# A change to a kernel

A Trainium2 kernel in raw Bass. Each change is traced through the code before it is run; then its result is given, and at the end why.

## The inputs

From the reference program:

~~~python
D_MODEL = 2048
BATCH = 1
SEQ = 256
DEPTH = 2
Q_BLOCK = 128
ROPE_THETA = 500000.0
ROPE_FRACTION_DENOM = 4
NORM_EPS = 1e-6
A_HEADS = 4
A_QK_DIM = 64
A_V_DIM = 128
B_HEADS = 4
B_HEAD_DIM = 128
IDX_HEADS = 8
IDX_DIM = 64
IDX_TOPK_MAX = 256
C_HEADS = 8
C_NOPE_DIM = 128
C_ROPE_DIM = 64
C_QK_DIM = C_NOPE_DIM + C_ROPE_DIM
C_V_DIM = 128
C_KV_RANK = 512
N_BRANCHES = 3
A_OUT = A_HEADS * A_V_DIM
B_OUT = B_HEADS * B_HEAD_DIM
C_OUT = C_HEADS * C_V_DIM
MIX_WIDTH = A_OUT + B_OUT + C_OUT
IN_WIDTHS = (
    A_HEADS * 2 * A_QK_DIM,
    A_HEADS * 2 * A_QK_DIM,
    A_OUT,
    B_HEADS * B_HEAD_DIM,
    B_HEAD_DIM,
    B_HEAD_DIM,
    IDX_HEADS * IDX_DIM,
    IDX_DIM,
    IDX_HEADS,
    C_HEADS * C_QK_DIM,
    C_KV_RANK,
    C_ROPE_DIM,
    N_BRANCHES * D_MODEL,
)
IN_WIDTH = sum(IN_WIDTHS)
D_FF = ((8 * D_MODEL + 3 * 256 - 1) // (3 * 256)) * 256
kernel_name = 'hybrid_gated_diff_dsa_mla_block'
_drawn_inputs = setup_inputs
def setup_inputs(seed: int = 0) -> dict:
    key = jax.random.key(seed)
    ks = jax.random.split(key, 20)
    def nrm(k, shape, scale):
        return jax.random.normal(k, shape, jnp.float32) * scale
    def gain(k, n):
        return 1.0 + 0.02 * jax.random.normal(k, (DEPTH, n), jnp.float32)
    return {
        'x': nrm(ks[0], (BATCH, SEQ, D_MODEL), 1.0),
        'attn_norm': gain(ks[1], D_MODEL),
        'w_in': nrm(ks[2], (DEPTH, D_MODEL, IN_WIDTH), D_MODEL ** -0.5),
        'a_q_norm': gain(ks[3], A_QK_DIM),
        'a_k_norm': gain(ks[4], A_QK_DIM),
        'a_lambda': nrm(ks[5], (DEPTH, 4, A_QK_DIM), 0.1),
        'a_sub_norm': gain(ks[6], A_V_DIM),
        'b_q_norm': gain(ks[7], B_HEAD_DIM),
        'b_k_norm': gain(ks[8], B_HEAD_DIM),
        'idx_k_norm': gain(ks[9], IDX_DIM),
        'c_q_norm': gain(ks[10], C_QK_DIM),
        'c_kv_norm': gain(ks[11], C_KV_RANK),
        'w_kv_b': nrm(ks[12], (DEPTH, C_KV_RANK, C_HEADS * (C_NOPE_DIM + C_V_DIM)), C_KV_RANK ** -0.5),
        'c_k_norm': gain(ks[13], C_QK_DIM),
        'w_branch': nrm(ks[14], (DEPTH, MIX_WIDTH, D_MODEL), MIX_WIDTH ** -0.5),
        'w_out': nrm(ks[15], (DEPTH, D_MODEL, D_MODEL), D_MODEL ** -0.5),
        'ffn_norm': gain(ks[16], D_MODEL),
        'w_gate_up': nrm(ks[17], (DEPTH, D_MODEL, 2 * D_FF), D_MODEL ** -0.5),
        'w_down': nrm(ks[18], (DEPTH, D_FF, D_MODEL), D_FF ** -0.5),
    }
def setup_inputs(seed=0):
    import zlib
    import numpy as np
    out = dict(_drawn_inputs(seed))
    spreads = {}
    factors = {'attn_norm': 3.419,
     'a_q_norm': 8.0,
     'a_k_norm': 8.0,
     'a_sub_norm': 7.711,
     'b_q_norm': 8.0,
     'b_k_norm': 8.0,
     'idx_k_norm': 6.831,
     'c_q_norm': 8.0,
     'c_kv_norm': 8.0,
     'c_k_norm': 8.0,
     'ffn_norm': 2.701}
    for name, (base, spread) in spreads.items():
        noise = np.random.default_rng([zlib.crc32(name.encode()), seed]).standard_normal(out[name].shape)
        drawn = base * np.exp(spread * noise) if base else spread * noise
        out[name] = __import__('jax').numpy.asarray(drawn.astype(out[name].dtype))
    for name, factor in factors.items():
        out[name] = (out[name] * factor).astype(out[name].dtype)
    return out
~~~

## The kernel

This version passes the check below. Parts that the changes do not touch are left out, as marked.

~~~python
import math
from contextlib import ExitStack, contextmanager
import numpy as np
import concourse.bass as bass
from concourse import mybir
from concourse.alu_op_type import AluOpType as ALU
F32 = mybir.dt.float32
F32R = mybir.dt.float32r
ACT = mybir.ActivationFunctionType
AX = mybir.AxisListType.X
ds = bass.ds
P = 128
SEQ, D, DEPTH = 256, 2048, 2
NT = SEQ // P
KT = D // P
A_HEADS, A_QK, A_V = 4, 64, 128
B_HEADS, B_DIM = 4, 128
I_HEADS, I_DIM = 8, 64
C_HEADS, C_NOPE, C_ROPE, C_V, C_RANK = 8, 128, 64, 128, 512
C_QK = C_NOPE + C_ROPE
# ... lines 21 to 23 left out
D_FF = ((8 * D + 3 * 256 - 1) // (3 * 256)) * 256
W_COLS = [2 * A_HEADS * A_QK, 2 * A_HEADS * A_QK, A_HEADS * A_V, B_HEADS * B_DIM, B_DIM, B_DIM,
          I_HEADS * I_DIM, I_DIM, I_HEADS, C_HEADS * C_QK, C_RANK, C_ROPE]
AQ, AK, AV, BQ, BK, BV, IQ, IK, IW, CQ, CKV, CKR, GATES = [sum(W_COLS[:n]) for n in range(len(W_COLS) + 1)]
N = 512
KU = 2
RING = 4
UB = 8
PROJ1, PROJ2 = 6, 4
STUB = GATES - (PROJ1 + PROJ2 - 1) * N
NG = 3 * D // N
NC = D // N
NF = D_FF // N
B_A = PROJ1 + PROJ2
# ... lines 38 to 45 left out
G_A, G_KV, G_C, ACT_GROUPS = B_A, B_A + A_HEADS, B_A + A_HEADS + NC, B_A + NG + NC
# ... lines 47 to 50 left out
KEYS = 3 * P
# ... lines 52 to 55 left out
ROPE_AT = {"a": 0, "b": 2 * ROT["a"], "c": 2 * (ROT["a"] + ROT["b"])}
# ... lines 57 to 69 left out
class Steps:
    def __init__(self, eng, sem, mark):
        self.eng, self.sem, self.mark, self.base, self.n = eng, sem, mark, 0, 0
    def hold(self):
        self.eng.sem_inc(self.mark, 1)
    def __call__(self, ins, wait=True):
        self.n += 1
        ins.then_inc(self.sem, 1)
        if wait:
            self.eng.wait_ge(self.sem, self.base + self.n)
    @contextmanager
    def turn(self, i, count, stride):
        base, n = self.base, self.n
        self.base, self.n = base + n + i * stride, 0
        yield
        assert 0 < self.n < stride, (self.n, stride)
        self.eng.sem_inc(self.sem, stride - self.n)
        self.base, self.n = base, n + count * stride
def hybrid_trunk(nc, x, attn_norm, w_in, a_q_norm, a_k_norm, a_lambda, a_sub_norm, b_q_norm, b_k_norm,
# ... lines 89 to 93 left out
    with ExitStack() as ctx:
        def sb(name, shape, dt=F32):
            return ctx.enter_context(nc.sbuf_tensor(name, shape, dt))
        def sem(name):
            return ctx.enter_context(nc.semaphore(name))
        acc = ctx.enter_context(nc.psum_tensor("acc", [P, 8, 512], F32))
        xs = sb("xs", [P, NT, D])
        opa = [sb("opa_hi", [P, KT, SEQ], F32R), sb("opa_lo", [P, KT, SEQ], F32R)]
        opb = [sb("opb_hi", [P, KT, SEQ], F32R), sb("opb_lo", [P, KT, SEQ], F32R)]
# ... lines 103 to 105 left out
        arena = sb("arena", [P, NT * (GATES + C_HEADS * (C_NOPE + C_V))])
        nat = sb("nat", [P, NT, N])
        tmp = sb("tmp", [P, 1024])
# ... lines 109 to 112 left out
        ident = sb("ident", [P, P])
        causal = sb("causal", [P, KEYS])
        gcol = sb("gcol", [P, 72])
        gnow = sb("gnow", [P, 2 * KT + 4])
# ... lines 117 to 130 left out
        proj = arena[:, 0:NT * GATES].rearrange("p (t n) -> p t n", t=NT)
        kv = arena[:, NT * GATES:].rearrange("p (t h n) -> p t h n", t=NT, h=C_HEADS)
        kv_rows = arena[:, NT * GATES:].rearrange("p (t n) -> p t n", t=NT)
        gates = arena[:, A_HEADS * A_V:A_HEADS * A_V + 13 * NT * N].rearrange("p (k n) -> p k n", n=NT * N)
# ... lines 135 to 141 stand in the diff
        qk_n, k_r, q_r = part(0, 512), part(512, SEQ), (part(768, SEQ), part(1536, SEQ))
        iq_t, bq_t, ik_t = part(1024, SEQ), part(1280, SEQ), part(1536, SEQ)
        ik_rows = part(1792, NT * P).rearrange("p (t n) -> p t n", t=NT)
        rope_q = part(2048, 2 * NT * C_ROPE).rearrange("p (f t n) -> p f t n", f=2, t=NT)
        qr_all = proj[:, :, IQ:IQ + C_HEADS * C_ROPE]
# ... lines 147 to 152 stand in the diff
        sg = part(1024, NT * N).rearrange("p (t n) -> p t n", t=NT)
        gg = part(2048, NT * N).rearrange("p (t n) -> p t n", t=NT)
        raw_landed = [sem(f"raw_landed{s}") for s in range(RING)]
        hi_ready, unit_done = sem("hi_ready"), sem("unit_done")
        lo_ready = sem("lo_ready")
        act_emptied, dve_emptied = sem("act_emptied"), sem("dve_emptied")
        attn_landed, const_landed, gains_landed = sem("attn_landed"), sem("const_landed"), sem("gains_landed")
        stored = [sem(f"stored{j}") for j in range(NC)]
        x_ready = [sem(f"x_ready{j}") for j in range(NC)]
        rope_landed = sem("rope_landed")
        half_t, half_hi, half_lo, gcol_out = sem("half_t"), sem("half_hi"), sem("half_lo"), sem("gcol_out")
        zeros_ready, top_rows, top_added = sem("zeros_ready"), sem("top_rows"), sem("top_added")
        pool_const, gcol_t, gains_free = sem("pool_const"), sem("gcol_t"), sem("gains_free")
        dve_step, dve_mark = sem("dve_step"), sem("dve_mark")
        var_ready, root_ready = sem("var_ready"), sem("root_ready")
        rx_ready, rs_ready = sem("rx_ready"), sem("rs_ready")
        gnow_ready = sem("gnow_ready")
        x_t, x_hi, x_lo = sem("x_t"), sem("x_hi"), sem("x_lo")
        m_rows, m_t, m_hi, m_lo = sem("m_rows"), sem("m_t"), sem("m_hi"), sem("m_lo")
        ckv_t, ckv_hi, ckv_lo = sem("ckv_t"), sem("ckv_hi"), sem("ckv_lo")
        ao_rows, ao_t, ao_hi, ao_lo = sem("ao_rows"), sem("ao_t"), sem("ao_hi"), sem("ao_lo")
        i_staged, i_t, i_sb, i_scored, i_relu, i_summed = (sem("i_staged"), sem("i_t"), sem("i_sb"),
                                                           sem("i_scored"), sem("i_relu"), sem("i_summed"))
        lam_dots, lam_exp = sem("lam_dots"), sem("lam_exp")
        head = {h: {n: sem(f"{h}_{n}") for n in ("staged", "qk_t", "qk_sb", "scored", "maxed", "exped", "p_ready",
                                                  "p_t", "p_sb", "o_done", "o_hi", "o_out")} for h in "abc"}
# ... lines 179 to 184 stand in the diff
        r_kv = rs[:, 72:74]
        block = ctx.enter_context(nc.Block())
        def units(l, blk):
            return l * (BLOCKS * UB) + blk * UB
        def lo_count(n, m):
            return n + (m + 1 + RING)
        def bank(pair, t=None, n=N):
            return acc[:, 2 * pair:2 * pair + 2, 0:n] if t is None else acc[:, 2 * pair + t, 0:n]
        @block.sync
        def _(sp):
# ... lines 195 to 261 left out
            for j in range(NC - 1):
                sp.wait_ge(x_ready[j], 16 * (DEPTH + 1))
                sp.dma_start(out_rows[:, :, j * N:(j + 1) * N], xs[:, :, j * N:(j + 1) * N]).then_inc(stored[j], 16)
            for t in range(NT):
                sp.wait_ge(top_added if t == 0 else x_ready[NC - 1], 1 if t == 0 else 16 * (DEPTH + 1))
# ... lines 267 to 270 left out
        def _(pool):
            pool.memset(ident[:, :], 0.0).then_inc(pool_const, 1)
            pool.memset(causal[:, :], 0.0).then_inc(pool_const, 1)
            pool.sem_inc(lo_ready, RING)
            pool.wait_ge(pool_const, 2)
            pool.affine_select(out=ident[:, :], in_=ident[:, :], compare_op=ALU.not_equal, fill=1.0, base=0,
                               pattern=[[-1, P]], channel_multiplier=1).then_inc(pool_const, 1)
            for b in (0, 2):
# ... lines 279 to 284 stand in the diff
                s = m % RING
                pe.wait_ge(hi_ready, n + (m + 1))
                for k in range(KU):
# ... lines 288 to 292 left out
                for k in range(KU):
                    for t in range(NT):
                        mm = pe.matmul(bank(pair, t, width), op[0][:, kt + k, t * P:(t + 1) * P], w_lo[:, s, k, 0:width],
                                       start=False, stop=(last and k == KU - 1))
                mm.then_inc(unit_done, 1)
            def last_unit(n, m, op, kt, pair, width=N):
# ... lines 299 to 301 left out
                for t in range(NT):
# ... lines 303 to 306 left out
                    for k in range(KU):
                        mm = pe.matmul(bank(pair, t, width), op[0][:, kt + k, t * P:(t + 1) * P], w_lo[:, s, k, 0:width],
                                       start=False, stop=(k == KU - 1))
                    mm.then_inc(unit_done if t else top_rows, 1)
            def whole(n, m0, op, pair, after, width=N, need=None):
                for m in range(UB):
                    if need:
                        need(m)
                    unit(n, m0 + m, op, KU * m, pair, m == 0, m == UB - 1, width)
                    if m in after:
                        after[m]()
            def rows_to_cols(b0, rows, tiles=4):
                for k in range(tiles):
                    for t in range(NT):
                        at = k * SEQ + t * P
                        mm = pe.transpose(acc[:, b0 + at // 512, at % 512:at % 512 + P],
                                          rows[:, t, k * P:(k + 1) * P], ident[:, :])
                return mm
            def scores(out, q, k, done):
                for j in range(len(q)):
                    pe.matmul(out[:, 0:P], q[j][:, 0:P], k[j][:, 0:P], start=(j == 0), stop=(j == len(q) - 1))
                for j in range(len(q)):
                    mm = pe.matmul(out[:, P:KEYS], q[j][:, P:SEQ], k[j], start=(j == 0), stop=(j == len(q) - 1))
                if done is not None:
                    mm.then_inc(done, 1)
            def probs_t(b, e, done):
                for j in range(3):
                    mm = pe.transpose(acc[:, b, j * P:(j + 1) * P], e[:, j * P:(j + 1) * P], ident[:, :])
                mm.then_inc(done, 1)
            def out_t(b, v, pt, done):
                pe.matmul(acc[:, b, 0:SEQ], v[:, 0], pt[:, 0:SEQ], start=True, stop=False)
                pe.matmul(acc[:, b, P:SEQ], v[:, 1], pt[:, SEQ:KEYS], start=False, stop=True).then_inc(done, 1)
# ... lines 339 to 341 left out
            pe.sem_inc(unit_done, RING)
# ... lines 343 to 346 left out
            pe.transpose(acc[:, 7, 0:DEPTH * KT], small[0:DEPTH * KT, 0:P],
                         ident[0:DEPTH * KT, 0:DEPTH * KT]).then_inc(gcol_t, 1)
            def other_norms():
                pe.wait_ge(const_landed, 16 * 2)
                pe.wait_ge(gnow_ready, 1)
                pe.transpose(acc[:, 7, 0:72], small[0:72, 0:P], ident[0:72, 0:72]).then_inc(gcol_t, 1)
            def first_half(half):
                for k in (0, 1) if half == 0 else (2, 3):
                    for t in range(NT):
                        at = k * SEQ + t * P
                        mm = pe.transpose(acc[:, 4 + at // 512, at % 512:at % 512 + P], xs[:, t, k * P:(k + 1) * P], ident[:, :])
                mm.then_inc(half_t if half == 0 else x_t, 1)
            def first_x_cols(l, j):
                pe.wait_ge(x_ready[j], l * 16 + 16)
                rows_to_cols(2 * j, xs[:, :, j * N:(j + 1) * N]).then_inc(x_t, 1)
            for l in range(DEPTH):
# ... lines 363 to 383 left out
                for e in range(2):
                    pe.wait_ge(act_emptied, l * ACT_GROUPS + (e + 1))
                    whole(units(l, 0), e * UB, opa, e, rest if e == 0 else {}, N, need_x if e == 0 else None)
                with pe.Fori(1, PROJ1 // 2) as i:
                    n = pe.snap(units(l, 0) + i * (2 * UB))
                    g = pe.snap(l * ACT_GROUPS + i * 2)
                    for e in range(2):
                        pe.wait_ge(act_emptied, g + (e + 1))
                        whole(n, e * UB, opa, e, {}, N)
                for i in range(PROJ2 // 2):
                    n = units(l, PROJ1 + i * 2)
                    g = l * ACT_GROUPS + PROJ1 + i * 2
# ... lines 396 to 409 stand in the diff
                                    pe.transpose(acc[:, 4, SEQ + t * P:SEQ + (t + 1) * P], ik_rows[:, t], ident[:, :])
                                    pe.transpose(acc[:, 5, t * P:(t + 1) * P], proj[:, t, BK:BK + P], ident[:, :])
                            at = IQ + (i * 2 + e) * P
                            for t in range(NT):
                                mm = pe.transpose(acc[:, 4, t * P:(t + 1) * P], proj[:, t, at:at + P], ident[:, :])
                            mm.then_inc(i_t, 1)
                        def pair_scores():
                            pe.wait_ge(i_sb, h + (e + 1))
                            for m in range(2):
# ... lines 419 to 425 stand in the diff
                    n = units(l, B_A + i * 2)
                    g = l * ACT_GROUPS + G_A + i * 2
# ... lines 428 to 446 stand in the diff
                            probs_t(4, e_sb[:, 0], A["p_t"])
                        def a_out():
                            pe.wait_ge(A["p_sb"], h + (e + 1))
                            pe.wait_ge(A["o_out"], h + (e + 1))
                            pt = p_t[:, 0]
                            at = AV + (i * 2 + e) * A_V
                            v_rows = proj[:, :, at:at + A_V]
                            pe.matmul(acc[:, 7, 0:P], pt[:, 0:P], v_rows[:, 0], start=True, stop=True)
# ... lines 455 to 464 stand in the diff
                        unit(n, 2 * j + u, opb, KU * u, j % 2, u == 0, u == 1)
                B, C = head["b"], head["c"]
                for i in range(C_HEADS // 2):
                    n = units(l, B_C + i * 2)
                    g = l * ACT_GROUPS + G_C + i * 2
                    h = l * C_HEADS + i * 2
                    hb = l * B_HEADS + i
                    for e in range(2):
                        pe.wait_ge(act_emptied, g + (e + 1))
                        hc = i * 2 + e
                        def c_t():
                            pe.wait_ge(C["staged"], h + (e + 1))
                            for t in range(NT):
# ... lines 478 to 483 left out
                                mm = pe.transpose(acc[:, 4, SEQ + t * P:SEQ + (t + 1) * P], kv[:, t, hc, 0:C_NOPE],
                                                  ident[:, :])
                            mm.then_inc(C["qk_t"], 1)
                        def c_scores():
                            pe.wait_ge(C["qk_sb"], h + (e + 1))
# ... lines 489 to 496 left out
                        def b_t():
                            at = BQ + i * B_DIM
                            for t in range(NT):
                                mm = pe.transpose(acc[:, 5, t * P:(t + 1) * P], proj[:, t, at:at + B_DIM], ident[:, :])
                            mm.then_inc(B["qk_t"], 1)
                        def b_scores():
                            pe.wait_ge(B["qk_sb"], hb + 1)
# ... lines 504 to 515 left out
                def branches(n, j, after):
                    for r, (pair, k0, us) in enumerate(((0, 4, (0, 1)), (3, 8, (2, 3, 4, 5)), (1, 0, (6, 7)))):
                        pe.wait_ge(dve_emptied, l * DVE_GROUPS + j * 3 + (r + 1))
                        if after is first_chunk:
                            if r == 0:
                                pe.wait_ge(act_emptied, l * ACT_GROUPS + (ACT_GROUPS - 1 + 2))
                                pe.wait_ge(B["o_out"], (l + 1) * B_HEADS + 1)
                            if r == 2:
                                pe.wait_ge(act_emptied, (l + 1) * ACT_GROUPS + 2)
# ... lines 525 to 603 left out
        def _(act):
            def copy(out, in_, scale=1.0):
                return act.activation(out, in_, ACT.Copy, scale=scale)
# ... lines 607 to 611 left out
            def through(n, nq, m0, after, units_=UB):
                for m in range(UB):
                    if m < units_:
                        hi(n, nq, m0 + m + RING)
                    if m in after:
                        after[m](n)
# ... lines 618 to 627 left out
            def split_hi(value, t_sem, dst, b0, gain, h_sem):
                act.wait_ge(t_sem, value)
                src = acc[:, b0:b0 + 2, :].rearrange("p b (k s) -> p (b k) s", s=SEQ)
                if gain is None:
                    copy(dst, src).then_inc(h_sem, 1)
                    return
                for k in range(4):
                    ins = copy(dst[:, k], src[:, k], gain[:, k:k + 1])
                ins.then_inc(h_sem, 1)
            row = 0
            for g in (attn_norm, ffn_norm, c_kv_norm):
                rows = g.rearrange("l (k p) -> (l k) p", p=P)
# ... lines 640 to 643 left out
            act.sem_inc(m_lo, 1)
            act.sem_inc(h_sb, 1)
            copy(root_sb[:, 47:48], ident[:, 0:1])
            for l in range(DEPTH):
# ... lines 648 to 652 left out
                if l == 0:
                    src = acc[:, 4:6, :].rearrange("p b (k s) -> p (b k) s", s=SEQ)
                    act.wait_ge(half_t, 1)
                    copy(opa[0][:, 0], src[:, 0], gnow[:, 0:1])
                    copy(opa[0][:, 1], src[:, 1], gnow[:, 1:2]).then_inc(half_hi, 1)
# ... lines 658 to 660 left out
                    copy(opa[0][:, 3], src[:, 3], gnow[:, 3:4]).then_inc(x_hi, 1)
                    hi(n, nq, 1)
                    src = acc[:, 2:4, :].rearrange("p b (k s) -> p (b k) s", s=SEQ)
                    act.wait_ge(x_t, 2)
                    copy(opa[0][:, 4], src[:, 0], gnow[:, 4:5])
                    copy(opa[0][:, 5], src[:, 1], gnow[:, 5:6]).then_inc(half_hi, 1)
                    copy(opa[0][:, 6], src[:, 2], gnow[:, 6:7])
                    copy(opa[0][:, 7], src[:, 3], gnow[:, 7:8]).then_inc(x_hi, 1)
# ... lines 669 to 681 left out
                def leave_proj(n, m, pair, col, width=N):
# ... lines 683 to 686 left out
                    ins.then_inc(act_emptied, 1)
# ... lines 688 to 696 left out
                for i in range(PROJ2 // 2):
                    n, nq = bases(l, PROJ1 + i * 2)
                    h = l * PROJ2 + i * 2
                    for e in range(2):
                        def pair_sb(n):
                            act.wait_ge(i_t, h + (e + 1))
                            if h + e == l * PROJ2:
                                copy(ik_t, acc[:, 4, SEQ:2 * SEQ])
                                copy(bk_t[:, :], acc[:, 5, 0:SEQ])
                            copy(iq_t, acc[:, 4, 0:SEQ]).then_inc(i_sb, 1)
                        def pair_relu(n):
                            act.wait_ge(i_scored, h + (e + 1))
                            act.wait_ge(i_summed, h + (e + 1))
                            act.activation(s_sb, acc[:, 6:8, 0:KEYS], ACT.Relu).then_inc(i_relu, 1)
# ... lines 711 to 719 stand in the diff
                    done(n, m)
                    act.wait_ge(gate_saved, saved)
                    for t in range(NT):
                        ins = copy(nat[:, t], bank(e, t), rx[:, t:t + 1])
                    ins.then_inc(act_emptied, 1)
                    act.wait_ge(act_emptied, value)
                    act.dma_start(gate_store[ds(chunk, 1)].rearrange("a p n -> p (a n)"),
                                  nat.rearrange("p t n -> p (t n)")).then_inc(gate_saved, 16)
                def exps(S, value, maps):
                    act.wait_ge(S["maxed"], value)
                    for m in maps:
                        for t, (a, b) in enumerate(SEG):
                            ins = act.activation(e_sb[:, m, a:b], s_sb[:, m, a:b], ACT.Exp, bias=nmax[:, m, t:t + 1],
                                                 accum_out=sums[:, m, t:t + 1])
                    ins.then_inc(S["exped"], 1)
                A, B, C = head["a"], head["b"], head["c"]
                for i in range(A_HEADS // 2):
# ... lines 737 to 745 stand in the diff
                        def a_o(n):
                            act.wait_ge(A["o_done"], h + (e + 1))
                            copy(proj[:, :, ds(AQ + i * (2 * A_V) + e * A_V, A_V)],
                                 acc[:, 7, 0:SEQ].rearrange("p (t n) -> p t n", t=NT)).then_inc(A["o_out"], 1)
                        def leave(n):
                            save_gate(n, e * UB + 7, e, l * ACT_GROUPS + i * 2 + (2 + G_A + e + 1),
                                      l * NG + i * 2 + e, l * (NG * 16) + i * 32 + (16 * e + 16))
# ... lines 753 to 759 stand in the diff
                    j = m // 2
                    done(n, m)
                    copy(kv_rows[:, :, j * N:(j + 1) * N], bank(j % 2)).then_inc(act_emptied, 1)
                through(n, nq, 0, {m: (lambda n, m=m: leave_kv(m)) for m in (1, 3, 5, 7)} |
                        {6: lambda n: root(l * ROOTS + 3, stats[:, 0:34], root_sb[:, 0:34])})
                for i in range(C_HEADS // 2):
# ... lines 766 to 768 left out
                    for e in range(2):
                        def c_qk_sb(n):
                            act.wait_ge(C["qk_t"], h + (e + 1))
# ... lines 772 to 776 left out
                            copy(qk_n, acc[:, 4, :]).then_inc(C["qk_sb"], 1)
                        def c_exps(n):
                            exps(C, h + (e + 1), (0,))
                        def b_sb(n):
                            if e == 0:
                                act.wait_ge(B["qk_t"], hb + 1)
                                copy(bq_t[:, :], acc[:, 5, 0:SEQ]).then_inc(B["qk_sb"], 1)
                            else:
                                act.wait_ge(B["p_t"], hb + 1)
                                copy(p_t[:, 1], acc[:, 5, 0:KEYS]).then_inc(B["p_sb"], 1)
                        def c_p_sb(n):
# ... lines 788 to 791 left out
                            copy(p_t[:, 0, SEQ:KEYS], acc[:, 4, SEQ:KEYS], r_kv[:, 1:2]).then_inc(C["p_sb"], 1)
# ... lines 793 to 865 left out
                def x_hi_of(j):
                    split_hi(l * (2 * NC) + (NC + j + 1), x_t, opb[0][:, 4 * j:4 * j + 4], 4,
                             gnow[:, KT + 4 * j:KT + 4 * j + 4], x_hi)
# ... lines 869 to 872 left out
                def sigmoids(n, m, value):
                    done(n, m)
                    act.wait_ge(dve_emptied, value)
# ... lines 876 to 891 stand in the diff
                def first_sig(n):
                    act.wait_ge(rx_ready, l * 2 + 2)
                    sigmoids(n, UB - 1, l * DVE_GROUPS + (CREDIT + V_FF))
                through(n, nq, 0, {1: lambda n: x_hi_of(NC - 1), 4: first_ffn, 7: first_sig})
# ... lines 896 to 914 stand in the diff
                        through(n, nq, e * UB, {1: lambda n: jit(l * NF + i * 2 + (e + 4), i * 2 + (e + 2), e)})
                n, nq = bases(l, BLOCKS - 2)
                through(n, nq, 0, {1: lambda n: jit(l * NF + (NF + 1), NF - 1, 0)})
# ... lines 918 to 920 left out
        def _(dve):
            step = Steps(dve, dve_step, dve_mark)
            def wait(s, v):
                dve.wait_ge(s, v)
# ... lines 925 to 927 left out
                return ap.unsqueeze(3).to_broadcast([P, ap.shape[1], ap.shape[2], n])
            def over(ap, h):
                return ap.unsqueeze(2).to_broadcast([P, ap.shape[1], h, ap.shape[2]])
            def gain(at, d, h):
# ... lines 932 to 937 stand in the diff
                step(tt(v, src, src, ALU.mult))
                step(dve.tensor_reduce(dst, v, AX, ALU.add))
            def rope(X, h, rot, at):
                half = rot // 2
                ta = tmp[:, 0:NT * h * rot].rearrange("p (t h d) -> p t h d", t=NT, h=h)
                tb = tmp[:, 512:512 + NT * h * rot].rearrange("p (t h d) -> p t h d", t=NT, h=h)
                cc, ss = rope_sb[:, :, at:at + rot], rope_sb[:, :, at + rot:at + 2 * rot]
# ... lines 945 to 950 left out
            def reciprocal_roots(value, a, b, out, ready):
                v, r, y, z = stats[:, a:b], root_sb[:, a:b], tmp[:, 0:b - a], tmp[:, 64:64 + b - a]
                wait(root_ready, value)
# ... lines 954 to 963 left out
            def row_factors(l, which, value):
                step(dve.tensor_reduce(stats[:, 0:NT], xsq[:, :, :], AX, ALU.add))
                mean(0, NT, D).then_inc(var_ready, 1)
                wait(var_ready, value)
                reciprocal_roots(value, 0, NT, rx[:, 2 * which:2 * which + 2], rx_ready)
                wait(rx_ready, l * 2 + which + 1)
            def split_lo(value, h_sem, hi_, lo_, b0, gain_, l_sem):
                wait(h_sem, value)
                src = acc[:, b0:b0 + 2, :].rearrange("p b (k s) -> p (b k) s", s=SEQ)
                if gain_ is None:
                    tt(lo_, src, hi_.bitcast(F32), ALU.subtract).then_inc(l_sem, 1)
                    return
                for k in range(4):
                    ins = dve.scalar_tensor_tensor(lo_[:, k], src[:, k], gain_[:, k:k + 1], hi_[:, k].bitcast(F32),
                                                   ALU.mult, ALU.subtract)
                ins.then_inc(l_sem, 1)
            def softmax_in(S, value, b0, maps, scale, mask):
                m0, m1 = maps[0], maps[-1] + 1
                k = m1 - m0
                wait(S["scored"], value)
# ... lines 984 to 990 left out
            def softmax_out(S, value, m):
                wait(S["exped"], value)
# ... lines 993 to 998 left out
            def lo(n, m):
                s = m % RING
                wait(hi_ready, n + (m + 1))
                tt(w_lo[:, s], raw[:, s], w_hi[:, s].bitcast(F32), ALU.subtract).then_inc(lo_ready, 1)
            def through(n, m0, after, units_=UB, before={}):
                for m in range(UB):
                    for f in before.get(m, ()):
                        f()
                    if m < units_:
                        lo(n, m0 + m + RING)
                    for f in after.get(m, ()):
                        f()
# ... lines 1011 to 1038 left out
            for l in range(DEPTH):
                A, B, C = head["a"], head["b"], head["c"]
# ... lines 1041 to 1050 left out
                if l == 0:
                    for j, b0 in ((0, 4), (1, 2)):
                        src = acc[:, b0:b0 + 2, :].rearrange("p b (k s) -> p (b k) s", s=SEQ)
# ... lines 1054 to 1085 left out
                def latent_tables():
                    half, at = C_ROPE // 2, ROPE_AT["c"]
# ... lines 1088 to 1095 left out
                def projected(block):
                    wait(act_emptied, l * ACT_GROUPS + (2 + block + 1))
# ... lines 1098 to 1147 left out
                for i in range(PROJ2):
# ... lines 1149 to 1153 left out
                    def norm_b():
                        b1 = heads(proj[:, :, ds(BQ + i * B_DIM, B_DIM)], 1)
                        normed(b1, 1, B_DIM, r_bq[:, :, ds(i, 1)], gain(GBQ, B_DIM, 1), ROT["b"], ROPE_AT["b"])
                    def pair_sums():
                        wait(i_relu, l * PROJ2 + i + 1)
                        for m in range(2):
                            for t, (a, b) in enumerate(SEG):
                                ins = dve.scalar_tensor_tensor(score_i[:, a:b], s_sb[:, m, a:b],
                                                               iws[:, t, ds(i * 2 + m, 1)], score_i[:, a:b],
                                                               ALU.mult, ALU.add)
                                if (m, t) != (1, 1):
# ... lines 1165 to 1181 stand in the diff
                step(tt(lam[:, 4:5], lam[:, 2:3], lam[:, 3:4], ALU.subtract))
                step(dve.tensor_scalar(lam[:, 5:6], lam[:, 4:5], laminit[:, ds(l, 1), 0:1].rearrange("p a b -> p (a b)"),
                                       None, ALU.add))
                s_cq = stats[:, 0:16].rearrange("p (t h) -> p t h", t=NT)
# ... lines 1186 to 1188 left out
                def ao_squares(i):
                    wait(A["o_out"], l * A_HEADS + i + 2)
                    squares(heads(proj[:, :, AQ + i * A_V:AQ + (i + 1) * A_V], 1), s_ao[:, :, i:i + 1])
# ... lines 1192 to 1194 left out
                for i in range(A_HEADS):
                    h = l * A_HEADS + i
                    n = units(l, B_A + i)
                    def cq_squares():
                        at = CQ + i * (2 * C_QK)
                        squares(heads(proj[:, :, at:at + 2 * C_QK], 2), s_cq[:, :, i * 2:i * 2 + 2])
                    def q_rope():
                        half, at = C_ROPE // 2, CQ + i * (2 * C_QK)
# ... lines 1203 to 1210 left out
                    def q_zeros():
# ... lines 1212 to 1216 left out
                    def a_probs():
                        wait(A["exped"], h + 1)
# ... lines 1219 to 1227 left out
                        ins.then_inc(A["p_ready"], 1)
                    def take_8():
                        step.hold()
                        for t, (a, b) in enumerate(SEG):
                            step(dve.max(top8[:, t], score_i[:, a:b]), t == 1)
                        step.hold()
                        for t, (a, b) in enumerate(SEG):
                            step(dve.match_replace(score_i[:, a:b], top8[:, t], score_i[:, a:b], TAKEN), t == 1)
# ... lines 1236 to 1242 stand in the diff
                def means():
                    step(mean(0, 16, C_QK), False)
                    step(mean(16, 24, A_V), False)
                    step(mean(24, 26, C_RANK))
                    step(dve.reciprocal(stats[:, 44:46], stats[:, 24:26]))
                def k_squares(j):
                    wait(act_emptied, l * ACT_GROUPS + (2 + G_KV + j + 1))
# ... lines 1250 to 1265 left out
                def stage_k(hc):
# ... lines 1267 to 1272 left out
                    ins.then_inc(C["staged"], 1)
# ... lines 1274 to 1276 left out
                for hc in range(C_HEADS):
# ... lines 1278 to 1289 left out
                    def out_lo(S, value, b, kt):
                        wait(S["o_hi"], value)
# ... lines 1292 to 1300 left out
                    before = {4: [c_in], 5: [lambda: softmax_out(C, h + 1, 0)]}
# ... lines 1302 to 1314 left out
                    if hc == C_HEADS - 1:
                        after[7] = [lambda: dve.sem_inc(gains_free, 1), lambda: dve.sem_inc(ao_rows, 1), lambda: c_lo(hc)]
                    through(units(l, B_C + hc), 0, after, UB, before)
                m_ = nat[:, :, :]
                def merge_part(j, n, e0, r, piece):
                    pair, last = ((0, 1), (3, 5), (1, 7))[r]
                    wait(unit_done, n + (RING + last + 1))
# ... lines 1322 to 1355 left out
                def gate_part(j):
                    wait(sig_ready, l * NF + j + 1)
# ... lines 1358 to 1364 left out
                def up_part(j, n):
                    wait(unit_done, n + (RING + 2 * UB))
                    for t in range(NT):
                        ins = dve.scalar_tensor_tensor(nat[:, t], bank(1, t), rx[:, 2 + t:3 + t], gg[:, t],
                                                       ALU.mult, ALU.mult)
                        if t == 0:
                            step(ins, False)
# ... lines 1372 to 1379 stand in the diff
                    tt(opa[1][:, s], hid_t[:, ds(kk * 4, 4)], opa[0][:, s].bitcast(F32), ALU.subtract).then_inc(jit_lo, 1)
                n = units(l, B_FF)
                through(n, 0, {2: [lambda: x_chunk_lo(NC - 1)], 3: [lambda: chunk_squares(NC - 1)],
                               4: [lambda: row_factors(l, 1, l * ROOTS + 5)]})
                through(n, UB, {1: [lambda: gate_part(0)], 7: [lambda: up_part(0, n)]})
                with dve.Fori(1, NF - 1) as j, step.turn(j - 1, NF - 2, 16):
# ... lines 1386 to 1392 left out
                through(units(l, B_DN), 0, {
                    3: [lambda: dve.tensor_copy(gnow[:, 0:KT], gcol[:, ds(l * KT + KT, KT)]).then_inc(gnow_ready, 1)]})
# ... lines 1395 to 1406 left out
def kernel(**inputs):
# ... lines 1408 to 1414 left out
    for name, value in named:
        a = _np.ascontiguousarray(value)
        arrays[f"in_{name}_dram"] = a
        args.append(nc.dram_tensor(f"in_{name}_dram", a.shape, _mybir.dt.from_np(a.dtype), kind="ExternalInput").ap())
    shape = (1, SEQ, D)
    args.append(nc.dram_tensor("out_0_dram", shape, _mybir.dt.from_np(_np.dtype("float32")), kind="ExternalOutput").ap())
# ... lines 1421 to 1423 left out
~~~

## The check

Each version is built for the chip and then run in the instruction-level simulator with its race detector on. The run must end, and the outputs must be finite and agree with the reference within bounds. A version can fail by a data race, a semaphore race, a deadlock, NaN or inf, wrong values, a read of memory that it has not written, or a refusal by the build. The simulator fills memory that was never written with NaN and refuses most reads of bytes that still belong to an earlier tile.

## Change 1, to the kernel above

~~~diff
--- before.py
+++ after.py
@@ -135,7 +135,6 @@
         BRANCH_ORDER = (1, 2, 0)
         FIRST_PIECES = (0, 1, 5)
         hid_t = arena[:, 0:4 * NF * SEQ].rearrange("p (k s) -> p k s", k=4 * NF)
-        hid_blocks = tmp[:, :].rearrange("p (k j t s) -> p k j t s", k=4, j=4, t=NT)
         lamb = small[:, 3840:4096].rearrange("p (f d) -> p f d", f=4)
         def part(a, n):
             return small[:, a:a + n]
@@ -147,6 +146,9 @@
         kr_all = proj[:, :, AK:AK + C_HEADS * C_ROPE]
         s_sb = part(2304, 2 * KEYS).rearrange("p (m n) -> p m n", m=2)
         e_sb = part(3072, 2 * KEYS).rearrange("p (m n) -> p m n", m=2)
+        spare = arena[:, NT * GATES:].rearrange("p (a n) -> p a n", n=NT * N)
+        pre_turned, ak_turned = spare[:, 0], part(0, NT * N)
+        ckv_placed, aq_t, ak_t = [spare[:, a].rearrange("p (k s) -> p k s", k=4) for a in (1, 2, 3)]
         bk_t = sb("bk_t", [P, SEQ])
         p_t = sb("p_t", [P, 2, KEYS])
         t_row = part(0, NT * N).rearrange("p (t n) -> p t n", t=NT)
@@ -179,6 +181,7 @@
         gate_saved = sem("gate_saved")
         gate_back = [sem(f"gate_back{r}") for r in range(3)]
         gate_open = sem("gate_open")
+        aq_rows, ak_rows, a_placed, ckv_rows = sem("aq_rows"), sem("ak_rows"), sem("a_placed"), sem("ckv_rows")
         sig_ready, h_t, h_sb, jit_hi, jit_lo = (sem("sig_ready"), sem("h_t"), sem("h_sb"), sem("jit_hi"), sem("jit_lo"))
         r_cq = rs[:, 48:64].rearrange("p (t h) -> p t h", t=NT)
         r_ao = rs[:, 64:72].rearrange("p (t h) -> p t h", t=NT)
@@ -279,6 +282,23 @@
                 d = causal[:, b * P:(b + 1) * P]
                 pool.affine_select(out=d, in_=d, compare_op=ALU.is_ge, fill=NEG, base=0,
                                    pattern=[[-1, P]], channel_multiplier=1).then_inc(pool_const, 1)
+            def place(dst, blocks):
+                dst = dst.rearrange("p k (t i s) -> p k t i s", t=NT, i=4)
+                src = blocks.rearrange("p (k q t s) -> p k q t s", k=4, q=4, t=NT)
+                for q in range(4):
+                    for i in range(4):
+                        ins = pool.tensor_copy(dst[32 * q:32 * q + 32, :, :, i], src[32 * i:32 * i + 32, :, q])
+                return ins
+            for l in range(DEPTH):
+                pool.wait_ge(aq_rows, l + 1)
+                place(aq_t, pre_turned).then_inc(a_placed, 1)
+                pool.wait_ge(ckv_rows, l + 1)
+                place(ckv_placed, pre_turned).then_inc(ckv_t, 1)
+                pool.wait_ge(ak_rows, l + 1)
+                place(ak_t, ak_turned).then_inc(a_placed, 1)
+                for j in range(NF):
+                    pool.wait_ge(h_t, l * NF + j + 1)
+                    place(hid_t[:, 4 * j:4 * j + 4], tmp[:, :]).then_inc(h_sb, 1)
         @block.tensor
         def _(pe):
             def unit(n, m, op, kt, pair, first, last, width=N):
@@ -396,14 +416,7 @@
                     h = l * PROJ2 + i * 2
                     for e in range(2):
                         pe.wait_ge(act_emptied, g + (e + 1))
-                        last = i * 2 + e == PROJ2 - 1
-                        def ckv_cols():
-                            pe.wait_ge(act_emptied, l * ACT_GROUPS + (2 + PROJ1 + 2))
-                            pe.wait_ge(i_sb, h + e)
-                            rows_to_cols(4, proj[:, :, CKV:CKV + C_RANK]).then_inc(ckv_t, 1)
                         def pair_t():
-                            if last:
-                                pe.wait_ge(ckv_lo, l + 1)
                             if h + e == l * PROJ2:
                                 pe.wait_ge(i_staged, l + 1)
                                 for t in range(NT):
@@ -419,7 +432,7 @@
                                 r = slice(64 * m, 64 * m + 64)
                                 scores(acc[:, 6 + m, 0:KEYS], [iq_t[r, :]], [ik_t[r, :]],
                                        i_scored if m else None)
-                        whole(n, e * UB, opa, e, {4: pair_t, 5: pair_scores} | ({1: ckv_cols} if last else {}),
+                        whole(n, e * UB, opa, e, {4: pair_t, 5: pair_scores},
                               N if i or e else STUB)
                 A = head["a"]
                 for i in range(A_HEADS // 2):
@@ -428,19 +441,11 @@
                     h = l * A_HEADS + i * 2
                     for e in range(2):
                         pe.wait_ge(act_emptied, g + (e + 1))
-                        def a_t():
-                            pe.wait_ge(A["staged"], l + 1)
-                            for m, at in enumerate((AQ, AK)):
-                                for t in range(NT):
-                                    mm = pe.transpose(acc[:, 4, m * SEQ + t * P:m * SEQ + (t + 1) * P],
-                                                      proj[:, t, at + (i * 2 + e) * P:at + (i * 2 + e + 1) * P],
-                                                      ident[:, :])
-                            mm.then_inc(A["qk_t"], 1)
                         def a_scores():
-                            pe.wait_ge(A["qk_sb"], h + (e + 1))
+                            pe.wait_ge(a_placed, l * 2 + 2)
                             for m in range(2):
                                 r = slice(64 * m, 64 * m + 64)
-                                scores(acc[:, 5 + m, 0:KEYS], [qk_n[r, 0:SEQ]], [qk_n[r, SEQ:2 * SEQ]],
+                                scores(acc[:, 5 + m, 0:KEYS], [aq_t[r, i * 2 + e]], [ak_t[r, i * 2 + e]],
                                        A["scored"] if m else None)
                         def a_p_t():
                             pe.wait_ge(A["p_ready"], h + (e + 1))
@@ -455,10 +460,12 @@
                             pe.matmul(acc[:, 7, P:SEQ], pt[:, P:SEQ], v_rows[:, 0], start=True, stop=False)
                             pe.matmul(acc[:, 7, P:SEQ], pt[:, SEQ:KEYS], v_rows[:, 1], start=False,
                                       stop=True).then_inc(A["o_done"], 1)
-                        whole(n, e * UB, opa, e, {1: a_t, 2: a_scores, 5: a_p_t, 6: a_out})
+                        whole(n, e * UB, opa, e, {2: a_scores, 5: a_p_t, 6: a_out})
                 n = units(l, B_KV)
                 for j in range(NC):
                     pe.wait_ge(act_emptied, l * ACT_GROUPS + (G_KV + j + 1))
+                    if j == 0:
+                        pe.wait_ge(ckv_lo, l + 1)
                     if j == NC - 1:
                         pe.wait_ge(A["o_out"], (l + 1) * A_HEADS + 1)
                     for u in range(2):
@@ -711,9 +718,12 @@
                         def leave(n):
                             leave_proj(n, e * UB + 7, e, (PROJ1 + PROJ2 - 1 - e - 2 * i) * N, N if i or e else STUB)
                         def ckv_split(n):
-                            split_hi(l + 1, ckv_t, opb[0][:, 0:4], 4, gnow[:, 2 * KT:2 * KT + 4], ckv_hi)
+                            act.wait_ge(ckv_t, l + 1)
+                            for k in range(4):
+                                ins = copy(opb[0][:, k], ckv_placed[:, k], gnow[:, 2 * KT + k:2 * KT + k + 1])
+                            ins.then_inc(ckv_hi, 1)
                         through(n, nq, e * UB, {4: pair_sb, 6: pair_relu, 7: leave} |
-                                ({1: ckv_split} if i * 2 + e == PROJ2 - 1 else {}))
+                                ({5: ckv_split} if i * 2 + e == PROJ2 - 1 else {}))
                 act.wait_ge(lam_dots, l + 1)
                 act.activation(lam[:, 2:4], lam[:, 0:2], ACT.Exp).then_inc(lam_exp, 1)
                 def save_gate(n, m, e, value, chunk, saved):
@@ -737,9 +747,6 @@
                     n, nq = bases(l, B_A + i * 2)
                     h = l * A_HEADS + i * 2
                     for e in range(2):
-                        def a_qk_sb(n):
-                            act.wait_ge(A["qk_t"], h + (e + 1))
-                            copy(qk_n, acc[:, 4, :]).then_inc(A["qk_sb"], 1)
                         def a_p_sb(n):
                             act.wait_ge(A["p_t"], h + (e + 1))
                             copy(p_t[:, 0], acc[:, 4, 0:KEYS]).then_inc(A["p_sb"], 1)
@@ -753,7 +760,7 @@
                         def a_o_leave(n):
                             a_o(n)
                             leave(n)
-                        through(n, nq, e * UB, {1: a_qk_sb, 3: lambda n: exps(A, h + (e + 1), (0, 1)),
+                        through(n, nq, e * UB, {3: lambda n: exps(A, h + (e + 1), (0, 1)),
                                                 5: a_p_sb, 7: a_o_leave})
                 n, nq = bases(l, B_KV)
                 def leave_kv(m):
@@ -876,16 +883,6 @@
                     for t in range(NT):
                         ins = act.activation(sg[:, t], bank(0, t), ACT.Sigmoid, scale=rx[:, 2 + t:3 + t])
                     ins.then_inc(sig_ready, 1)
-                def hidden_sb(value, j, q):
-                    if q == 0:
-                        act.wait_ge(h_t, value)
-                    for i in range(4):
-                        dst = hid_t[32 * q:32 * q + 32, ds(j * 4, 4), :].rearrange("p k (t i s) -> p k t i s", t=NT, i=4)
-                        ins = copy(dst[:, :, :, i], hid_blocks[32 * i:32 * i + 32, :, q])
-                    if q == 3:
-                        ins.then_inc(h_sb, 1)
-                def hidden_of(value, j):
-                    return {1 + q: (lambda n, q=q: hidden_sb(value, j, q)) for q in range(4)}
                 n, nq = bases(l, B_FF)
                 def first_ffn(n):
                     root(l * ROOTS + 5, stats[:, 0:2], root_sb[:, 0:2])
@@ -896,19 +893,19 @@
                 through(n, nq, UB, {})
                 with act.Fori(1, NF - 1) as j:
                     n, nq = bases(l, B_FF, j, 2)
-                    through(n, nq, 0, hidden_of(l * NF + j, j - 1) | {
+                    through(n, nq, 0, {
                                        7: lambda n: sigmoids(n, UB - 1, l * DVE_GROUPS + j * 2 + (CREDIT + V_FF))})
                     through(n, nq, UB, {})
                 def jit(value, kk, slot):
                     act.wait_ge(h_sb, value)
                     copy(opa[0][:, JIT + 4 * slot:JIT + 4 * slot + 4], hid_t[:, ds(kk * 4, 4)]).then_inc(jit_hi, 1)
                 n, nq = bases(l, B_FF + 2 * (NF - 1))
-                through(n, nq, 0, hidden_of(l * NF + NF - 1, NF - 2) | {5: lambda n: jit(l * NF + 2, 0, 0),
+                through(n, nq, 0, {5: lambda n: jit(l * NF + 2, 0, 0),
                                    7: lambda n: sigmoids(n, UB - 1, l * DVE_GROUPS + (2 * (NF - 1) + CREDIT + V_FF))})
                 n, nq = bases(l, B_DN - 1)
                 through(n, nq, 0, {4: lambda n: jit(l * NF + 3, 1, 1)})
                 n, nq = bases(l, B_DN)
-                through(n, nq, 0, hidden_of(l * NF + NF, NF - 1))
+                through(n, nq, 0, {})
                 with act.Fori(0, (NF - 3) // 2) as i:
                     n, nq = bases(l, B_DN + 1, i, 2)
                     for e in range(2):
@@ -932,6 +929,9 @@
                 return gains[:, at:at + d].unsqueeze(1).unsqueeze(1).to_broadcast([P, NT, h, d])
             def heads(ap, h):
                 return ap.rearrange("p t (h d) -> p t h d", h=h)
+            def turn(blocks, rows):
+                return dve.transpose(blocks.rearrange("p (b t s) -> p t b s", b=N // 32, t=NT),
+                                     rows.rearrange("p t (b s) -> p t b s", s=32))
             def squares(src, dst):
                 h, d = src.shape[2], src.shape[3]
                 v = tmp[:, 0:NT * h * d].rearrange("p (t h d) -> p t h d", t=NT, h=h)
@@ -1165,17 +1165,27 @@
                                     step(ins, (m, t) == (0, 1))
                         ins.then_inc(i_summed, 1)
                         wait(i_summed, l * PROJ2 + i + 2)
+                    def turn_ckv():
+                        wait(a_placed, l * 2 + 1)
+                        turn(pre_turned, proj[:, :, CKV:CKR]).then_inc(ckv_rows, 1)
                     def ckv_split():
-                        split_lo(l + 1, ckv_hi, opb[0][:, 0:4], opb[1][:, 0:4], 4, gnow[:, 2 * KT:2 * KT + 4], ckv_lo)
+                        wait(ckv_hi, l + 1)
+                        for k in range(4):
+                            ins = dve.scalar_tensor_tensor(opb[1][:, k], ckv_placed[:, k], gnow[:, 2 * KT + k:2 * KT + k + 1],
+                                                           opb[0][:, k].bitcast(F32), ALU.mult, ALU.subtract)
+                        ins.then_inc(ckv_lo, 1)
                     before, after = {7: [pair_sums]}, {2: [norm_a], 3: [norm_b]}
                     if i == 0:
                         after[0] = [index_rows, norm_bk, lambda: dve.sem_inc(i_staged, 1), index_weights]
                     if i == 2:
                         after[4] = [shared_k]
                         after[5] = [latent_squares]
+                        after[6] = [turn_ckv]
+                    if i == 1:
+                        after[4] = [lambda: turn(pre_turned, proj[:, :, AQ:AK]).then_inc(aq_rows, 1)]
                     if i == PROJ2 - 1:
-                        before[2] = [ckv_split]
-                        after[3].append(lambda: dve.sem_inc(A["staged"], 1))
+                        after[3].insert(0, lambda: turn(ak_turned, proj[:, :, AK:AV]).then_inc(ak_rows, 1))
+                        after[6] = [ckv_split]
                     through(n, 0, after, UB, before)
                 step(tt(score_i[:, :], score_i[:, :], causal[:, :], ALU.add))
                 wait(lam_exp, l + 1)
@@ -1236,7 +1246,9 @@
                     rounds = TOPK // 8 // A_HEADS
                     assert rounds == 2
                     after = {0: [cq_squares], 5: [take_8], 6: [take_8], 7: [q_rope]}
-                    after[1] = [lambda: ao_squares(i - 1)] if i else [q_zeros]
+                    after[1] = [lambda: ao_squares(i - 1)] if i else []
+                    if i == 1:
+                        after[2] = [q_zeros]
                     if i == A_HEADS - 1:
                         after[7].append(mask)
                     through(n, 0, after, UB, {3: [a_in], 4: [a_probs]})
@@ -1372,8 +1384,7 @@
                     ins.then_inc(dve_emptied, 1)
                     wait(dve_emptied, l * DVE_GROUPS + j * 2 + (CREDIT + V_FF + 2))
                     wait(h_sb, l * NF + j + 1)
-                    dve.transpose(tmp[:, :].rearrange("p (b t s) -> p t b s", b=N // 32, t=NT),
-                                  nat.rearrange("p t (b s) -> p t b s", s=32)).then_inc(h_t, 1)
+                    turn(tmp[:, :], nat).then_inc(h_t, 1)
                 def jit(value, kk, slot):
                     wait(jit_hi, value)
                     s = slice(JIT + 4 * slot, JIT + 4 * slot + 4)
~~~

### Trace

1. The hunks in diff order.
- `hid_blocks` view of `tmp` removed.
- New views: `spare` (four 1024-column blocks of the kv part of `arena`), `pre_turned` = block 0, `ckv_placed`, `aq_t`, `ak_t` = blocks 1 to 3, `ak_turned` = `small[:, 0:1024]`.
- New semaphores `aq_rows`, `ak_rows`, `a_placed`, `ckv_rows`.
- Pool gains `place` (16 copies of 32 partitions) and a loop over layers serving aq, ckv, ak and the hidden blocks.
- PE loses `ckv_cols` (banks 4, 5) and the `ckv_lo` wait in `pair_t`.
- PE loses `a_t` (bank 4); `a_scores` waits for `a_placed` and reads `aq_t`/`ak_t`; the kv block waits for `ckv_lo`.
- ACT `ckv_split` reads `ckv_placed`, at step 5 instead of 1.
- ACT loses `a_qk_sb`, `hidden_sb` and `hidden_of`.
- DVE gains `turn`, three turns and a new `ckv_split` at step 6; `q_zeros` moves to head 1, step 2; `up_part` calls `turn`.

2. Space and extents. `GATES` = 5000, so the kv part starts at column 10000 of `arena` and is 2 * 2048 = 4096 columns wide: exactly four blocks of 1024. No memory is added. Only four semaphores are new.

3. Is `place` the right permutation? `turn` puts block b = 4k+q, tile t, at `(b t s)`, with columns of source block b on the partitions inside each 32x32 block. The copy takes partitions `32i` of block (k,q,t) to partitions `32q`, column `t*128 + 32i + s`. That is feature 128k+32q+c at token 128t+32i+s, the full transpose. The removed `hidden_sb` used the same mapping. `pool.tensor_copy` touches SBUF only, so the PSUM ban on GpSimd is not met. Source and destination quadrants differ; the Trainium skill does not say that this is refused on GpSimd. One increment sits on the last of 16 copies. The Trainium skill's GPSIMD engine page says that completion needs all eight cores, and each core works through its queue in order, so that increment covers the earlier copies. No copy reads what another wrote.

4. Pool waits. `a_placed` goes to 2l+1 after aq and 2l+2 after ak. `turn_ckv` waits for `l * 2 + 1` before overwriting `pre_turned`: layer 0 value 1, layer 1 value 3. In layer 1 the aq turn overwrites `pre_turned` after layer 0's ckv place, which fed ACT through `ckv_t`, then `ckv_hi`, which DVE waited for. Closed. DVE turns in the order aq (i=1), ckv (i=2), ak (i=3), and Pool waits in that order, so there is no cycle.

5. Is `proj` ready at each turn? CKV is columns 4424..4935. Groups leave in falling column order in this phase: group 6 at 4608 (stub of 392), group 7 at 4096. `latent_squares` already runs at i=2 step 5, before `turn_ckv` at step 6. The body of `norm_a` is left out; four calls over 16 heads of 64 fit AQ at i=0,1 and AK at i=2,3, matching the turn places. No verdict rests on that.

6. Does `h_sb` still count properly? ACT gives 1 at the start; Pool adds 1 per hidden block. DVE at block j waits for `l * NF + j + 1` before writing `tmp`, and Pool can add only after the matching `h_t`. ACT's `jit` for kk waits for kk+2: 2, 3, 4 at the start, and NF+1 = 12 for kk = 10. Each value covers its block. Closed.

7. Who overwrites the spare blocks? `hid_t` is 44*256 = 11264 columns, overlapping block 0 and 240 columns of block 1. Its last readers are ACT and DVE in `jit`; ACT's layer-1 `act_emptied` increments come after, and the pre-turn follows DVE's own reads. `leave_kv` j=0 writes columns 0..511 and 2048..2559 of the part, the latter in `aq_t`. It follows `done` of a kv unit, which PE issues after every `a_scores`; matmuls complete in program order. `ckv_placed` is read by DVE before `ckv_lo`, now waited for by PE at j = 0. Closed for these writers.

8. `ak_turned` overlaps `q_r` at 768. `q_zeros` now runs at head 1, step 2. Its body is left out, but head 0's `a_in` at step 3 waits for `scored`, which PE gives after `a_placed` 2l+2. Pool's reads are over by then. Closed.

9. Waits lost with `a_t` and `a_qk_sb`. Formerly `a_scores` waited for `A["qk_sb"]`, an ACT increment from the A block. It came after ACT's `pair_relu` of the last projection group, since ACT is strict FIFO. Now it has only `pe.wait_ge(a_placed, l * 2 + 2)`. Does anything else put that relu before `a_scores` writes bank 6?
- The relu: `act.activation(s_sb, acc[:, 6:8, 0:KEYS], ACT.Relu)`, at step 6 of group 9 (i=1, e=1), layer 0. It reads banks 6 and 7 on all partitions.
- The write: `scores(acc[:, 5 + m, 0:KEYS], ...)` with m=1 is bank 6, after unit 2 of group 10.
- `a_placed` = 2 comes from Pool after `ak_rows`, given by DVE at i=3 step 3. DVE waits for this relu only in `pair_sums`, `before[7]`. Not covered.

10. Does `act_emptied` cover it? PE at group 10, e=0, waits for `g + 1` = 11. `projected` shows the offset: group b has left at 2+b+1. So 11 means group 8 has left. Group 9 leaves at ACT step 7 with value 12, waited for only at e=1. Not covered.

11. Do weight waits cover it? Unit (10,2) is global unit 82 and needs `hi_ready` 83. ACT produces that by `hi(n, nq, m0 + m + RING)` at group 9, step m=6, before calling `after[6]`, the relu. Unit (10,3) would need the `hi` issued after the relu, but `a_scores` is called after unit 2. The low part of (10,2) is likewise made at DVE's step 6, ahead of `before[7]`. The lines between the `hi_ready` wait and the low matmuls are left out; `lo_count(n, m)` = n+m+1+RING fits the low part of this same unit, given Pool's initial RING. Not covered: the gap is one unit.

12. Other heads. DVE reads banks 5 and 6 in `a_in`; PE then waits for `p_ready` in `a_p_t` before the next head's scores. Closed. Bank 4 for `a_p_t` is covered by `i_sb` and later `p_sb`. Bank 5's last ACT reader, `bk_t`, precedes `i_sb`. Bank 7 is first rewritten by `a_out` at step 6, past unit 3's `hi`. Only head 0's bank 6 in each layer is exposed.

13. Weighing. The permutation, counts, aliases and slot order hold on the printed lines. What remains is the `pair_relu` read of bank 6 against the first `a_scores` write of bank 6, whose only former order went with `a_qk_sb`. The Trainium skill's PSUM page treats a TensorE write beside a ScalarE read of one bank and quadrant as a collision unless a semaphore separates them. Three PE units lie between in time, so values would probably be right, but a race detector working from waits should report the pair. The forecast is a data race on PSUM bank 6 in layer 0, head 0.

Verdict before the run: it fails with a data race (chance of passing: 20 in 100).

### Result

The version failed with a data race.

~~~text
PsumBankConflict: PSUM bank conflict (core 0): PE WRITE(acc) and the earlier Activation READ(acc) both use PSUM bank 6, partitions 0-31, and nothing orders them: the earlier instruction is Activation instruction #138 and engine PE is only synchronized with Activation instructions through #137.
Prior Instruction I-12438 : ACT Activation wait:S[i_summed]>=4 out=[dt.float32@small_set+2304:[[4096, 128], [1, 768]]] in=[dt.float32@acc_set+3072:[[4096, 128], [512, 2], [1, 384]], 0, 1, 0] func=ActivationFunctionType.Relu  update:S[i_relu]++1
Current Instruction I-3737 :  PE Matmult out=[dt.float32@acc_set+3072:[[4096, 128], [1, 128]]] in=[dt.float32@arena_set+915216:[[14096, 64], [1, 128]], dt.float32@arena_set+914192:[[14096, 64], [1, 128]]] start_tensor_calc=True stop_tensor_calc=True tile_size=(64, 128) tile_position=(64, 0) 
~~~

## Trying a fix

Steps 9 to 11 found this fault: the message names the Relu that waited for `i_summed` >= 4 as Activation #138, with PE ordered only through #137, on bank 6. `a_scores` needs that relu's own increment, `i_relu` at `(l + 1) * PROJ2`.

~~~diff
--- before.py
+++ after.py
@@ -444,4 +444,5 @@
                         def a_scores():
                             pe.wait_ge(a_placed, l * 2 + 2)
+                            pe.wait_ge(i_relu, (l + 1) * PROJ2)
                             for m in range(2):
                                 r = slice(64 * m, 64 * m + 64)
~~~

`i_relu` rises once per pair, four times a layer, so 4 and 8 name the last relus and also protect bank 7. That relu needs scores from group 9 and earlier DVE sums, nothing from group 10, so no cycle appears. The next layer's increments follow later PE scores, so the count is safe. The remaining risk is a second fault hidden behind the first, among the Pool copies or in left-out bodies such as `q_zeros`. Chance of passing: 82 in 100.

The patched version passed the check.

The pass confirms that the wait for the fourth relu's increment orders head 0's scores behind it; the patched version was not run on a chip. The patch cures the fault and undoes nothing of the change. At heads 1 to 3 the same wait is already met. At head 0 it gives up any overlap of the scores with that relu. The printed lines show no other place to mend.

## Why change 1 failed

Before the change, `a_scores` waited for `A["qk_sb"]`, which ACT incremented in group 10, behind the `pair_relu` of group 9 in its strict FIFO. That order went with `a_t` and `a_qk_sb`.

The deciding rule is in the message and in the Trainium skill's PSUM page: a TensorE write and a ScalarE read of one bank and quadrant must be ordered. The page reports `PSUM_COLLISION` and wrong reads when they overlap, so the result on a chip can be wrong. Nothing shown here measures whether they overlap in time.

The trace in hindsight. Steps 9 to 11 decided it and hold.

Step 13 is false in "Three PE units lie between in time". The last `hi` that PE needs before the scores is unit 82's, issued directly before the relu. Unit 82 and the relu both follow that `hi` and nothing orders them against each other, so no unit is certain to lie between the relu and the scores. "values would probably be right" was a guess.

Steps 5, 8, 11 and 12 lean on left-out bodies: `norm_a`, `q_zeros` and `a_in`, and the middle of `unit`. The message confirms step 11's conclusion. The patched version's pass settles, for the simulator, the doubts about the `place` mapping and quadrants, the `arena` and `small` aliases and the `h_sb` counts.

To carry over. When a PSUM staging copy and its semaphore are removed, list every earlier access on that engine which the semaphore also ordered, and check that some remaining wait still places the last read or write of each bank by another engine before the new access.
